# A change to a kernel

A Trainium2 kernel in raw Bass. Each change is traced through the code before it is run; then its result is given, and at the end why.

## The inputs

From the reference program:

~~~python
D_MODEL = 1024
BATCH = 1
SEQ = 512
DEPTH = 1
N_META = 16
ATT_HEADS = 8
ATT_KV_HEADS = 2
ATT_HEAD_DIM = 64
ATT_REP = ATT_HEADS // ATT_KV_HEADS
WINDOW = 128
BLOCK = 128
GLA_HEADS = 4
GLA_DK = 64
GLA_DV = 128
GLA_RANK = 16
GLA_TAU = 16.0
GLA_CHUNK = 64
N_DIR = 2
ATT_WIDTH = ATT_HEADS * ATT_HEAD_DIM
ATT_KV_WIDTH = ATT_KV_HEADS * ATT_HEAD_DIM
GLA_QK_WIDTH = GLA_HEADS * GLA_DK
GLA_WIDTH = GLA_HEADS * GLA_DV
MIX_WIDTH = ATT_WIDTH + GLA_WIDTH
PROJ_WIDTHS = (ATT_WIDTH, ATT_KV_WIDTH, ATT_KV_WIDTH, GLA_QK_WIDTH, GLA_QK_WIDTH, GLA_WIDTH, GLA_WIDTH, N_DIR * GLA_RANK)
IN_WIDTH = sum(PROJ_WIDTHS)
SPLIT_POINTS = tuple(int(v) for v in np.cumsum(PROJ_WIDTHS)[:-1])
D_FF = 2816
LN_EPS = 1e-5
DN_ALPHA = (2.0 * DEPTH) ** 0.25
DN_BETA = (8.0 * DEPTH) ** -0.25
kernel_name = "hymba_swa_gla_macaron_deepnorm_encoder"
_drawn_inputs = setup_inputs
def setup_inputs(seed: int = 0) -> dict:
    key = jax.random.key(seed)
    ks = jax.random.split(key, 24)
    nrm = jax.random.normal
    f32 = jnp.float32
    def gain(k, shape):
        return 1.0 + 0.02 * nrm(k, shape, f32)
    def small(k, shape, s=0.02):
        return s * nrm(k, shape, f32)
    return {
        'x': nrm(ks[0], (BATCH, SEQ, D_MODEL), f32),
        'meta_tokens': nrm(ks[1], (N_META, D_MODEL), f32),
        'ln_in_g': gain(ks[2], (D_MODEL,)),
        'ln_in_b': small(ks[3], (D_MODEL,)),
        'ffn1_ln_g': gain(ks[4], (DEPTH, D_MODEL)),
        'ffn1_ln_b': small(ks[5], (DEPTH, D_MODEL)),
        'ffn1_w_gate': nrm(ks[6], (DEPTH, D_MODEL, D_FF), f32) * D_MODEL ** -0.5,
        'ffn1_w_up': nrm(ks[7], (DEPTH, D_MODEL, D_FF), f32) * D_MODEL ** -0.5,
        'ffn1_w_down': nrm(ks[8], (DEPTH, D_FF, D_MODEL), f32) * (D_FF ** -0.5 * DN_BETA),
        'w_in': nrm(ks[9], (DEPTH, D_MODEL, IN_WIDTH), f32) * D_MODEL ** -0.5,
        'attn_sink': small(ks[10], (DEPTH, ATT_HEADS), 0.5),
        'gla_gate_w2': nrm(ks[11], (DEPTH, N_DIR, GLA_RANK, GLA_QK_WIDTH), f32) * GLA_RANK ** -0.5,
        'gla_gate_b': small(ks[12], (DEPTH, N_DIR, GLA_QK_WIDTH), 0.1),
        'gla_norm_g': gain(ks[13], (DEPTH, GLA_DV)),
        'w_out': nrm(ks[14], (DEPTH, MIX_WIDTH, D_MODEL), f32) * (MIX_WIDTH ** -0.5 * DN_BETA),
        'mix_ln_g': gain(ks[15], (DEPTH, D_MODEL)),
        'mix_ln_b': small(ks[16], (DEPTH, D_MODEL)),
        'ffn2_w_gate': nrm(ks[17], (DEPTH, D_MODEL, D_FF), f32) * D_MODEL ** -0.5,
        'ffn2_w_up': nrm(ks[18], (DEPTH, D_MODEL, D_FF), f32) * D_MODEL ** -0.5,
        'ffn2_w_down': nrm(ks[19], (DEPTH, D_FF, D_MODEL), f32) * (D_FF ** -0.5 * DN_BETA),
        'ffn2_ln_g': gain(ks[20], (DEPTH, D_MODEL)),
        'ffn2_ln_b': small(ks[21], (DEPTH, D_MODEL)),
    }
def setup_inputs(seed=0):
    import zlib
    import numpy as np
    out = dict(_drawn_inputs(seed))
    spreads = {}
    factors = {'attn_sink': 25.626,
     'gla_gate_b': 6.229,
     'gla_norm_g': 23.912,
     'mix_ln_g': 2.828,
     'mix_ln_b': 2.817,
     'ffn2_ln_g': 8.71,
     'ffn2_ln_b': 8.111}
    for name, (base, spread) in spreads.items():
        noise = np.random.default_rng([zlib.crc32(name.encode()), seed]).standard_normal(out[name].shape)
        drawn = base * np.exp(spread * noise) if base else spread * noise
        out[name] = __import__('jax').numpy.asarray(drawn.astype(out[name].dtype))
    for name, factor in factors.items():
        out[name] = (out[name] * factor).astype(out[name].dtype)
    return out
~~~

## The kernel

This version passes the check below. Parts that the changes do not touch are left out, as marked.

~~~python
import itertools
from contextlib import ExitStack
import numpy as np
import concourse.bass as bass
from concourse import mybir
F32 = mybir.dt.float32
F16 = mybir.dt.float16
I32 = mybir.dt.int32
ALU = mybir.AluOpType
ACT = mybir.ActivationFunctionType
AX = mybir.AxisListType
LARGEST = bass.bass_isa.ReduceOp.max
P = 128
D_MODEL, SEQ, N_META = 1024, 512, 16
T = SEQ + N_META
HALF = T // 2
KD = D_MODEL // P
D_FF = 2816
KF = D_FF // P
# ... lines 20 to 26 left out
CH = 88
NCH = T // CH
# ... lines 29 to 33 left out
SINK_COL = N_META
KEYS = T + 1
# ... lines 36 to 43 left out
N_GU, N_DN = KF, KD
IN_COLS = [N_DIR * RANK + 2 * P] + [2 * P] * 8
N_IN, N_OUT = len(IN_COLS), KD // 2
GU = [0, N_GU + N_DN + N_IN + N_OUT]
DN = [GU[0] + N_GU, GU[1] + N_GU]
IN0 = DN[0] + N_DN
OUT0 = IN0 + N_IN
GU_COLS = 2 * KD * P
DN_COLS = KF * P
OUT_COLS = KD * 2 * P
SLOT = DN_COLS
N_CONST = 5
N_TOK = SEQ // P
PRODUCTS = ((0, 0), (1, 0), (0, 1))
EXP_MASK = 0x7F800000
# ... lines 59 to 71 stand in the diff
def slopes():
    return [2.0 ** (-8.0 * (i + 1) / HEADS) for i in range(HEADS)]
def build(nc, x_in, meta_in, params, rel_in, head_in, ident_in, masks_in, reset_in, w2_in,
          gate, up, down, w_in, w_out, out):
    with ExitStack() as ctx:
        def sb(name, shape, dt=F32):
            return ctx.enter_context(nc.sbuf_tensor(name, shape, dt))
        def sem(name):
            return ctx.enter_context(nc.semaphore(name))
        PS = ctx.enter_context(nc.psum_tensor("PS", [P, 8, 512], F32))
        H = sb("H", [P, KD, T])
        X = sb("X", [P, KD, T])
        xs = sb("xs", [P, 2, KD, T], F16)
        stage = sb("stage", [P, 2, SLOT])
        wsp = sb("wsp", [P, 2, 2, SLOT], F16)
        big = sb("big", [P, (KF + 2) * T])
        hid = big[:, :].rearrange("p (m t) -> p m t", m=KF + 2)
        hid_s = big[:, :].bitcast(F16).rearrange("p (m s t) -> p m s t", m=KF + 2, s=2)
# ... lines 90 to 93 left out
        cmax = sb("cmax", [P, 2])
# ... lines 95 to 109 left out
        hmax = sb("hmax", [P, KF])
# ... lines 111 to 120 left out
        eps = sb("eps", [P, 2])
# ... lines 122 to 124 left out
        reset = sb("reset", [P, T])
        w2 = sb("w2", [N_DIR * RANK, N_DIR, PAIRS * P])
        rel = sb("rel", [P, S_MID + S_END])
        head = sb("head", [P, REP + HEADS])
# ... lines 129 to 135 stand in the diff
                 "X": [X[:, :, :].rearrange("p k t -> p (k t)"), 0, KD * T]}
        def part(pool, shape):
            buf, start, size = pools[pool]
            n = int(np.prod(shape[1:]))
# ... lines 140 to 155 left out
        gqT = part("X", [P, PAIRS, T])
        gkT = part("X", [P, PAIRS, T])
        V = part("X", [P, PAIRS, N_DIR, T])
# ... lines 159 to 171 left out
        pools["X"][1] = 0
        pools["big"][1] = mark_gv
        PT = [part(pool, [P, GROUPS, 4, REP * BLOCK]) for pool in ("X", "big")]
# ... lines 175 to 177 left out
        pools["X"][1] = 0
        o_squares, o_rms = [[part(pool, [P, 2, T]) for pool in ("X", "arena")] for _ in range(2)]
# ... lines 180 to 187 left out
        x_tok = X[:, :, :].rearrange("p k t -> p (k t)")[:, 0:N_TOK * D_MODEL].rearrange("p (i d) -> p i d", i=N_TOK)
# ... lines 189 to 192 left out
        SUM, MEAN, VAR, ROOT = range(4)
        META = N_TOK
# ... lines 195 to 222 left out
        w_loaded = [sem(f"w_loaded{i}") for i in range(2)]
# ... lines 224 to 232 left out
        warmed = sem("warmed")
# ... lines 234 to 236 left out
        w_max = sem("w_max")
# ... lines 238 to 323 left out
        def w_view(slot, part, kt, cols):
            return wsp[:, slot, part, 0:kt * cols].rearrange("p (k n) -> p k n", k=kt)
        Z = N_DIR * RANK
# ... lines 327 to 333 left out
        def unit_keys(n):
            blocks = [b for b in (n - 1, n, n + 1) if 0 <= b < NB]
            lo, hi = SINK_COL + 1 + BLOCK * blocks[0], SINK_COL + 1 + BLOCK * (blocks[-1] + 1)
            runs = [(0, hi)] if blocks[0] == 0 else [(0, SINK_COL + 1), (lo, hi)]
# ... lines 338 to 340 left out
        def chunk(ap, c):
            return ap[..., CH * c:CH * (c + 1)]
        def unit_cols(u):
            return sum(hi - lo for lo, hi in unit_keys(UNITS[u][0])[0])
# ... lines 345 to 347 left out
        def token_half(L, h):
            if L < 2:
                return slice(h * HALF, (h + 1) * HALF)
            return slice(N_META + h * SEQ // 2, N_META + (h + 1) * SEQ // 2)
# ... lines 352 to 355 left out
        def ln_cols(L):
            return slice(0 if L < 2 else N_META, T)
# ... lines 358 to 369 left out
        def _(sp):
            def load_gu(f, m, slot):
                sp.dma_start(stage[:, slot, 0:KD * P], gate[f][m]).then_inc(w_loaded[slot], 16)
                sp.dma_start(stage[:, slot, KD * P:GU_COLS], up[f][m]).then_inc(w_loaded[slot], 16)
            def load_halves(src, slot, cols):
                h = cols // 2
                sp.dma_start(stage[:, slot, 0:h], src[:, 0:h]).then_inc(w_loaded[slot], 16)
                sp.dma_start(stage[:, slot, h:cols], src[:, h:cols]).then_inc(w_loaded[slot], 16)
# ... lines 378 to 382 left out
            for f in range(2):
                for m in range(2):
                    if f:
                        sp.wait_ge(w_ready, GU[f] + m - 1)
                        load_gu(f, m, (GU[f] + m) % 2)
                with sp.Fori(0, (N_GU - 2) // 2) as i:
                    for t in range(2):
                        sp.wait_ge(w_ready, GU[f] + 1 + t + 2 * i)
                        load_gu(f, 2 * i + 2 + t, (GU[f] + t) % 2)
                with sp.Fori(0, N_DN // 2) as i:
                    for t in range(2):
                        sp.wait_ge(w_ready, DN[f] - 1 + t + 2 * i)
                        load_halves(down[f][2 * i + t], (DN[f] + t) % 2, DN_COLS)
                if f == 0:
                    for n in range(N_IN):
                        sp.wait_ge(w_ready, IN0 + n - 1)
                        load_halves(w_in[n], (IN0 + n) % 2, KD * IN_COLS[n])
# ... lines 400 to 407 left out
        def _(pe):
# ... lines 409 to 412 left out
            def layer_norm(L):
                for h in range(2):
                    pe.wait_ge(*((res_half, L) if h == 0 else (res_done, 2 + KD * L)))
                    nc.tensor.matmul(PS[:, ln_bank(L, 0, h), 0:ln_width(L)], ones[:, :], X[:, KD - 1, token_half(L, h)],
# ... lines 417 to 445 left out
            def gu_tile(c, slot, m, s, f, first=False):
                pe.wait_ge(w_ready, c + 1)
                pe.wait_ge(hid_done, KF * f + m + 1)
# ... lines 449 to 472 left out
            def res_tile(late, r, s, w, src, kt, k_sem=None, k0=0, norm=None, split_at=None, before_b=None):
                pe.wait_ge(res_done, r + 1)
                for k in range(kt):
# ... lines 476 to 481 left out
                    if k_sem is not None:
# ... lines 483 to 490 left out
                mm.then_inc(res_ready if split_at is None else res_ready_b, 1)
            def ffn(f):
# ... lines 493 to 501 left out
                pe.wait_ge(hid_done, 2 + KF * (f + 1) - 1)
# ... lines 503 to 510 left out
            def first_proj_tiles():
                pe.wait_ge(w_ready, IN0 + 1)
# ... lines 513 to 524 left out
            def proj_start(n):
                pe.wait_ge(w_ready, IN0 + TILES[n][2] + 1)
# ... lines 527 to 546 left out
            def proj_half(n, part):
                kind = TILES[n][0]
                if kind == "ak":
                    pe.wait_ge(w_ready, IN0 + N_IN)
                    pe.wait_ge(proj_done, n + 1 + part)
                    mm = proj_products(n, PS[:, 1 - part, 0:HALF], (P, part * HALF, (part + 1) * HALF), False)
                elif kind == "av":
                    pe.wait_ge(proj_done, n + 2)
                    for t in range(2 * part, 2 * part + 2):
                        lo = N_META + BLOCK * t
# ... lines 557 to 578 left out
            def gla_keys(j, n):
# ... lines 580 to 589 left out
                for s in range(2):
                    for d in range(N_DIR):
                        mm = nc.tensor.transpose(PS[0:CH, 6 + i % 2, (2 * s + d) * P:(2 * s + d + 1) * P],
                                                 chunk(k_ex[j][:, d, :], 2 * n + s), ident[:, :])
# ... lines 594 to 607 left out
            def a_scores(j, c):
# ... lines 609 to 615 left out
                for d in range(N_DIR):
                    for a in range(2):
                        rows = slice(DK * a, DK * (a + 1))
                        mm = nc.tensor.matmul(PS[0:CH, 2 + a, d * CH:(d + 1) * CH],
                                              chunk(k_in[j][rows, d, :], c), chunk(q_in[j][rows, d, :], c),
                                              start=True, stop=True)
                mm.then_inc(a_ready, 1)
            def outputs(j, c):
# ... lines 624 to 632 left out
                for a in range(2):
                    rows = slice(DK * a, DK * (a + 1))
# ... lines 635 to 638 left out
                    for d in dirs:
                        step = c if d == 0 else NCH - 1 - c
                        mm = nc.tensor.matmul(dst, state[j][rows, d, step, :], chunk(q_ex[j][rows, d, :], c),
# ... lines 642 to 732 left out
            def att_scores(u):
# ... lines 734 to 740 left out
                for g in range(GROUPS):
                    rows = slice(DH * g, DH * (g + 1))
# ... lines 743 to 745 left out
                    for lo, hi in runs:
                        mm = nc.tensor.matmul(dst[:, col:col + hi - lo], q, kT[rows, lo:hi], start=True, stop=True)
                        col += hi - lo
                mm.then_inc(s_ready, 1)
            def att_transposes(u):
                n, j = UNITS[u]
                _, blocks = unit_keys(n)
                for g in range(GROUPS):
# ... lines 754 to 762 left out
                    for b, lo in enumerate([0] + [SINK_COL + 1 + BLOCK * b for b in range(len(blocks))]):
                        mm = nc.tensor.transpose(PS[:, 4 + i % 3, b * P:(b + 1) * P], p[:, lo:lo + P], ident[:, :])
# ... lines 765 to 831 left out
        def _(act):
# ... lines 833 to 835 left out
            def square(L, h, k):
# ... lines 837 to 840 left out
                nc.scalar.activation(squares[:, n % 4, 0:ln_width(L)], X[:, k, token_half(L, h)], ACT.Square).then_inc(squared, 1)
            def tok_square(i):
                act.wait_ge(tok_mean, i + 1)
                nc.scalar.activation(tok_scratch[:, i, :], x_tok[:, i, :], ACT.Square, bias=tok(MEAN, i),
                                     accum_out=tok(VAR, i)).then_inc(tok_sq, 1)
            def tok_root(i):
                act.wait_ge(tok_sq, i + 1)
                nc.scalar.activation(tok(ROOT, i), tok(VAR, i), ACT.Sqrt, bias=eps[:, 0:1],
                                     scale=1.0 / D_MODEL).then_inc(tok_std, 1)
            def start_tokens():
                act.wait_ge(ready0, 6)
                nc.scalar.activation(warm[:, 1:2], eps[:, 0:1], ACT.Sqrt).then_inc(warmed, 1)
                act.wait_ge(meta_mean, 1)
                nc.scalar.activation(tok_scratch[:, META, 0:P], meta_x, ACT.Square, bias=tok(MEAN, META),
                                     accum_out=tok(VAR, META)).then_inc(meta_sq, 1)
# ... lines 856 to 858 left out
                nc.scalar.activation(tok(ROOT, META), PS[:, 3, P + 1:P + 2], ACT.Sqrt, bias=eps[:, 0:1]).then_inc(meta_std, 1)
# ... lines 860 to 862 left out
                nc.scalar.activation(tok_scratch[:, N_TOK + 1, :], x_tok[:, 2, :], ACT.Copy, accum_out=tok(SUM, 2)).then_inc(tok_sum_2, 1)
                tok_square(2)
                tok_root(2)
                split_hi(0, 0, GU_COLS)
# ... lines 867 to 870 left out
                for k in range(KD):
                    if k == 5:
                        split_hi(GU[0] + 1, 1, GU_COLS)
                    x = PS[:, 4 + k % 4, 0:SEQ]
                    act.wait_ge(tok_turned, k + 1)
                    nc.scalar.activation(xs[:, 0, k, N_META:T], x, ACT.Identity, scale=par_s[:, C_G[0] + k:C_G[0] + k + 1],
                                         bias=par_s[:, C_B[0] + k:C_B[0] + k + 1]).then_inc(x_hi, 1)
                    if k % 2 == 0:
# ... lines 879 to 884 stand in the diff
                    act.wait_ge(sq_added, ln_step(L, h, KD))
                    nc.scalar.activation(std[:, token_half(L, h)], PS[:, ln_bank(L, 1, h), 0:ln_width(L)], ACT.Sqrt,
                                         bias=eps[:, 1:2]).then_inc(std_ready, 1)
                t = ln_cols(L)
                for k in range(KD):
                    if chunk is not None and k == KD // 2:
                        split_hi(*chunk)
                    x = X[:, k, t]
                    act.wait_ge(normed, ln_late(L, k) + 1)
                    if L < 3:
                        nc.scalar.activation(xs[:, 0, k, t], x, ACT.Identity, scale=par_s[:, C_G[L] + k:C_G[L] + k + 1],
                                             bias=par_s[:, C_B[L] + k:C_B[L] + k + 1]).then_inc(x_hi, 1)
                    nc.scalar.activation(H[:, k, t], x, ACT.Identity, scale=par[:, C_G[L] + k:C_G[L] + k + 1],
                                         bias=par[:, C_B[L] + k:C_B[L] + k + 1]).then_inc(h_ready, 1)
            def split_hi(c, slot, cols):
                act.wait_ge(w_scale, 4 * c + 3)
                nc.scalar.activation(wsp[:, slot, 0, 0:cols], stage[:, slot, 0:cols], ACT.Copy,
                                     scale=wscale[:, slot:slot + 1]).then_inc(w_hi, 1)
            def silu_tile(c, slot, m, s, f):
                act.wait_ge(gu_ready, KF * f + m + 1)
                act.wait_ge(out_scale, c + 1)
                nc.scalar.activation(tokens(f, tmp_a[:, s, :]), acc(f, 4 * s), ACT.Silu,
                                     scale=oscale[:, slot:slot + 1]).then_inc(silu_ready, 1)
            def ffn(f):
                for m in range(2):
                    c = GU[f] + m
# ... lines 911 to 917 stand in the diff
                        silu_tile(c, slot, 2 * i + 2 + t, t, f)
                def hidden_hi(first, last):
                    for m in range(first, last):
                        i = HID[f] if m < KF_A else HID_B[f]
                        if m in (0, KF_A):
                            act.wait_ge(h_step, 4 * i + 3)
                            act.wait_ge(hid_done, 2 + KF * f + (KF_A if m == 0 else KF))
                        if m >= 2:
# ... lines 926 to 946 stand in the diff
                        act.wait_ge(res_ready_b, KD * f + q)
                        split_hi(c, c % 2, DN_COLS if q < N_DN - 1 else KD * IN_COLS[0])
            def proj_out(n):
                kind, i, c, _ = TILES[n]
                bank = 2 * (n % 2) if n < GG else n % 2
                slot = (IN0 + c) % 2
# ... lines 953 to 956 left out
                act.wait_ge(out_scale, IN0 + c + 1)
                if kind == "z":
                    last = out(halves(zT), pair(bank, Z))
                elif kind == "g":
                    last = out(sg[:, i, N_META:T], PS[:, bank, 0:SEQ], ACT.Silu)
                elif kind == "gv":
                    last = out(gv[:, i % NCH, 2 * P * (i // NCH):2 * P * (i // NCH + 1)], PS[0:CH, bank, 0:2 * P])
                elif kind == "aq":
                    act.wait_ge(q_scale, i + 1)
                    back = qscale[:, i:i + 1]
                    last = out(qT[:, i, N_META:T], PS[:, bank, 0:SEQ])
                elif kind == "ak":
                    out(kT[:, 0:N_META], PS[:, 1, 0:N_META])
                    out(kT[:, N_META + 1:HALF + 1], PS[:, 1, N_META:HALF])
                    last = out(kT[:, HALF + 1:KEYS], PS[:, 0, 0:HALF])
                elif kind == "av":
                    out(av[:, 1:NB + 1, :], PS[:, 0, :].rearrange("p (t n) -> p t n", n=P))
                    last = out(av[0:N_META, 0, :], PS[0:N_META, 1, 0:P])
                else:
                    last = out(halves({"gq": gqT, "gk": gkT}[kind][:, i, :]), pair(bank))
                last.then_inc(proj_done, 1)
            def gates_abs(q):
                act.wait_ge(gate_ready, q + 1)
                bank = 6 if q == 1 else 4
                nc.scalar.activation(halves(tmp_a[:, q % 2, :]), pair(bank), ACT.Abs,
# ... lines 982 to 1010 left out
            def outputs_out(j, c):
                n = j * NCH + c
                act.wait_ge(o_ready, n + 1)
                nc.scalar.activation(chunk(gO[:, 2 * j:2 * j + 2, :], c), PS[:, 4:6, 0:CH], ACT.Copy).then_inc(o_done, 1)
            def projection_hi(i):
                split_hi(IN0 + i, (IN0 + i) % 2, KD * 2 * P)
            def mixer_projections():
# ... lines 1018 to 1081 left out
                split_hi(OUT0, OUT0 % 2, OUT_COLS)
# ... lines 1083 to 1090 left out
            def norm_root(h):
                j, a = divmod(h, 2)
                act.wait_ge(o_ssum, h + 1)
                nc.scalar.activation(o_rms[j][:, a, N_META:T], PS[:, 6 + a, 0:SEQ], ACT.Sqrt,
                                     bias=eps[:, 0:1]).then_inc(o_std, 1)
            def att_exp(u):
                cols = unit_cols(u)
                for g in range(GROUPS):
# ... lines 1099 to 1101 left out
                    nc.scalar.activation(p, p, ACT.Exp, scale=-1.0, bias=smin[:, i:i + 1],
                                         accum_out=ssum[:, i:i + 1]).then_inc(p_exp, 1)
# ... lines 1104 to 1114 left out
            def block_cols(n):
                return slice(N_META + n * BLOCK, N_META + (n + 1) * BLOCK)
# ... lines 1117 to 1133 left out
            layer_norm(1, (IN0 + 1, (IN0 + 1) % 2, KD * 2 * P))
# ... lines 1135 to 1147 left out
            for n in range(N_OUT):
# ... lines 1149 to 1151 left out
                split_hi(c, c % 2, OUT_COLS if n < N_OUT - 1 else GU_COLS)
            layer_norm(2, (GU[1] + 1, (GU[1] + 1) % 2, GU_COLS))
# ... lines 1154 to 1156 left out
        def _(dve):
            def add_tile(L, n):
# ... lines 1159 to 1162 left out
                nc.vector.tensor_tensor(x_sum[:, t], X[:, 0, t] if n == 1 else x_sum[:, t], X[:, n, t], ALU.add).then_inc(x_summed, 1)
            def centre(L, h):
                dve.wait_ge(mean_ready, 2 * (L - 1) + h + 1)
                for k in range(KD):
                    x = X[:, k, token_half(L, h)]
                    nc.vector.tensor_tensor(x, x, PS[:, ln_bank(L, 0, h), 0:ln_width(L)], ALU.subtract).then_inc(centred, 1)
# ... lines 1169 to 1175 stand in the diff
                    dve.wait_ge(h_ready, ln_late(L, k) + 1)
                    nc.vector.scalar_tensor_tensor(xs[:, 1, k, t], H[:, k, t], xscale[:, L:L + 1],
                                                   xs[:, 0, k, t], ALU.mult, ALU.subtract).then_inc(x_ready, 1)
                for h in range(2):
# ... lines 1180 to 1185 stand in the diff
                    nc.vector.tensor_tensor(X[:, k, t], X[:, k, t], rstd[:, t], ALU.mult).then_inc(normed, 1)
                    if k >= 2 and L < 3:
                        split_lo(k - 2)
# ... lines 1189 to 1196 left out
                nc.vector.tensor_scalar(scale.bitcast(I32), neg, (2 * 127 + EXP_TOP) * EXP_ONE, None, ALU.add).then_inc(signal, 1)
                nc.vector.tensor_scalar(inv.bitcast(I32), neg, -1.0, -EXP_TOP * EXP_ONE, ALU.mult, ALU.add).then_inc(signal, 1)
            def hidden_max(f, m):
                nc.vector.tensor_reduce(hmax[:, :].unsqueeze(2)[:, m, :], hid[:, m + 2, ln_cols(2 * f)], AX.X, ALU.max,
                                        apply_absolute_value=True).then_inc(h_max, 1)
            def chunk_max(c, slot, half_c, cols, tile=None, f=0):
                one = slice(slot, slot + 1)
                if tile is not None:
                    dve.wait_ge(hid_done, 2 + KF * f + tile + 1)
                dve.wait_ge(w_loaded[slot], 32 * half_c + 32)
                nc.vector.tensor_reduce(cmax[:, one], stage[:, slot, 0:cols], AX.X, ALU.max,
                                        apply_absolute_value=True).then_inc(w_max, 1)
                if tile is not None:
                    hidden_max(f, tile)
            def split(c, slot, cols, xf=None, used=None):
                chunk_scale(c, slot, xf, used)
                chunk_lo(c, slot, cols)
            def chunk_scale(c, slot, xf=None, used=None):
                one = slice(slot, slot + 1)
                dve.wait_ge(w_all, c + 1)
                scale_of(call[:, one], cexp[:, one], cneg[:, one], wscale[:, one], winv[:, one], w_scale, 4 * c)
                if used is not None:
                    dve.wait_ge(proj_done, used)
                if xf is not None:
                    out_scale_of(c, slot, xf)
            def chunk_lo(c, slot, cols):
                one = slice(slot, slot + 1)
                dve.wait_ge(w_hi, c + 1)
                nc.vector.scalar_tensor_tensor(wsp[:, slot, 1, 0:cols], stage[:, slot, 0:cols], wscale[:, one],
                                               wsp[:, slot, 0, 0:cols], ALU.mult, ALU.subtract).then_inc(w_ready, 1)
# ... lines 1227 to 1230 left out
            def hidden_tile(m, slot, s, f):
                dve.wait_ge(silu_ready, KF * f + m + 1)
                nc.vector.scalar_tensor_tensor(tokens(f, hid[:, m + 2, :]), acc(f, 4 * s + 2), oscale[:, slot:slot + 1],
                                               tokens(f, tmp_a[:, s, :]), ALU.mult, ALU.mult).then_inc(hid_done, 1)
            def residual_tile(n, s, r, slot, L, r_b=None):
                last = n == KD - 1
                dve.wait_ge(res_ready, r + 1)
                late = L > 1
                def add(bank, scale, to):
                    if not last:
                        nc.vector.scalar_tensor_tensor(tokens(late, X[:, n, :]), acc(late, bank), scale, tokens(late, to[:, n, :]),
                                                       ALU.mult, ALU.add).then_inc(res_done, 1)
                        return
                    for h in range(2):
                        t = token_half(L, h)
                        nc.vector.scalar_tensor_tensor(X[:, n, t], acc_half(late, bank, h), scale, to[:, n, t],
                                                       ALU.mult, ALU.add).then_inc(res_half if h == 0 else res_done, 1)
                if r_b is None:
                    add(2 * s, oscale[:, slot:slot + 1], H)
                else:
                    nc.vector.scalar_tensor_tensor(tokens(late, X[:, n, :]), acc(late, 2 * s), oscale[:, slot:slot + 1],
# ... lines 1252 to 1254 left out
                    add(4 + 2 * s, oscale_b[:, slot:slot + 1], X)
                if 0 < n < KD - 1:
                    add_tile(L, n)
            def back_scale(i, share):
                one = slice(i, i + 1)
                dve.wait_ge(h_all, i + 1)
                scale_of(hall[:, one], hexp[:, one], hneg[:, one], hscale[:, one], hinv[:, one], h_step, 4 * i)
                dve.wait_ge(h_step, 4 * i + 4)
                nc.vector.tensor_scalar(xinv[:, XF_FOUND + i:XF_FOUND + i + 1], hinv[:, one], share, None, ALU.mult).then_inc(xf_done, 1)
            def ffn(f):
                def step(m):
                    c = GU[f] + m
                    last = m == KF - 1
                    cols = DN_COLS if last else GU_COLS
                    if m:
                        chunk_max(c + 1, (c + 1) % 2, (c + 1) // 2, cols, m - 1, f)
                        split(c + 1, (c + 1) % 2, cols, None if last else XF_GU[f])
                    else:
                        chunk_lo(c + 1, (c + 1) % 2, cols)
                    hidden_tile(m, c % 2, m % 2, f)
                def largest_hidden(i, first, last, reductions):
                    dve.wait_ge(h_max, (KF + 2) * f + last + reductions)
                    nc.vector.tensor_reduce(hm[:, i:i + 1], hmax[:, first:last], AX.X, ALU.max).then_inc(h_max, 1)
                def written_max(m):
                    dve.wait_ge(hid_done, 2 + KF * f + m + 1)
                    hidden_max(f, m)
                def hidden_lo(first, last):
                    for m in range(first, last):
                        i = HID[f] if m < KF_A else HID_B[f]
                        dve.wait_ge(hs_hi, KF * f + m + 1)
                        t = ln_cols(2 * f)
                        nc.vector.scalar_tensor_tensor(hid_s[:, m, 1, t], hid[:, m + 2, t], hscale[:, i:i + 1], hid_s[:, m, 0, t],
# ... lines 1287 to 1330 stand in the diff
                    c = DN[f] + q
                    out_scale_of(c, c % 2, XF_FOUND + HID[f])
                    nc.vector.tensor_tensor(oscale_b[:, c % 2:c % 2 + 1], winv[:, c % 2:c % 2 + 1],
                                            xinv[:, XF_FOUND + HID_B[f]:XF_FOUND + HID_B[f] + 1],
                                            ALU.mult).then_inc(out_scale_b, 1)
                    if 0 < q < N_DN - 1 or q and f == 0:
                        cols, xf = (DN_COLS, None) if q < N_DN - 1 else (KD * IN_COLS[0], XF_IN)
                        chunk_max(c + 1, (c + 1) % 2, (c + 1) // 2, cols)
# ... lines 1339 to 1421 left out
            def projection_max(i):
                chunk_max(IN0 + i, (IN0 + i) % 2, (IN0 + i) // 2, KD * 2 * P)
            def projection_scale(i):
                c = IN0 + i
                if i == N_IN:
                    chunk_scale(c, c % 2)
                    return
                chunk_scale(c, c % 2, XF_INQ if i in (1, 6, 7) else XF_IN, 2 + LAST_OF[i - 2] + 1)
# ... lines 1430 to 1434 left out
            def projection_lo(i):
                chunk_lo(IN0 + i, (IN0 + i) % 2, KD * 2 * P)
# ... lines 1437 to 1515 left out
            def gate_bound():
                dve.wait_ge(proj_done, 2 + GG + G_HEADS)
                for h in range(G_HEADS):
                    nc.vector.tensor_reduce(mmax[:, h:h + 1], sg[:, h, N_META:T], AX.X, ALU.max,
                                            apply_absolute_value=True).then_inc(m_part, 1)
                nc.vector.tensor_reduce(mbound[:, 0:1], par[:, C_NORM:C_NORM + 1], AX.X, ALU.max,
                                        apply_absolute_value=True).then_inc(m_part, 1)
                dve.wait_ge(m_part, G_HEADS + 1)
                nc.vector.tensor_reduce(mbound[:, 1:2], mmax[:, 0:G_HEADS], AX.X, ALU.max).then_inc(m_part, 1)
# ... lines 1525 to 1527 left out
            def value_bound():
                dve.wait_ge(proj_done, 2 + len(TILES))
                nc.vector.tensor_reduce(mmax[:, G_HEADS:G_HEADS + 1], av[:, 1:NB + 1, :], AX.XY, ALU.max,
                                        apply_absolute_value=True).then_inc(m_part, 1)
                nc.vector.tensor_reduce(mmax[0:N_META, G_HEADS + 1:G_HEADS + 2], av[0:N_META, 0, :], AX.X, ALU.max,
                                        apply_absolute_value=True).then_inc(m_part, 1)
                dve.wait_ge(m_part, G_HEADS + 5)
                nc.vector.tensor_reduce(mbound[:, 3:4], mmax[:, G_HEADS:G_HEADS + 2], AX.X, ALU.max).then_inc(m_part, 1)
                dve.wait_ge(m_part, G_HEADS + 6)
                nc.vector.tensor_tensor(hm[:, MIX:MIX + 1], mbound[:, 2:3], mbound[:, 3:4], ALU.max).then_inc(m_max, 1)
            def norm_step(n):
                h, step = divmod(n, NORM_STEPS)
                o, rms = gO[:, h, N_META:T], o_rms[h // 2][:, h % 2, N_META:T]
                if step == 0:
                    dve.wait_ge(o_sq, h + 1)
                    nc.vector.tensor_tensor(o, o, sg[:, h, N_META:T], ALU.mult).then_inc(o_gated, 1)
                elif step < 5:
                    dve.wait_ge(o_std, h + 1)
                    q = rms[:, (step - 1) * (SEQ // 4):step * (SEQ // 4)]
# ... lines 1547 to 1551 left out
            def att_max(u):
# ... lines 1553 to 1557 left out
                for g in range(GROUPS):
# ... lines 1559 to 1567 left out
                    nc.vector.tensor_tensor_reduce(out=score_buf(i)[:, 0:cols], in0=PS[:, 2 * (u % 2) + g, 0:cols], in1=bias, scale=-slope,
                                                   scalar=-NEG, op0=ALU.add, op1=ALU.min,
                                                   accum_out=smin[:, i:i + 1]).then_inc(s_max, 1)
# ... lines 1571 to 1580 left out
            def att_out_lo(n):
                t = slice(N_META + n * BLOCK, N_META + (n + 1) * BLOCK)
# ... lines 1583 to 1589 left out
            def layer_norm_scales():
                dve.wait_ge(par_loaded, 16)
                nc.vector.tensor_reduce(bmax[:, :], par[:, 0:48].rearrange("p (v k) -> p v k", k=KD), AX.X, ALU.max,
                                        apply_absolute_value=True).then_inc(b_max, 1)
# ... lines 1594 to 1609 left out
            def tok_total(i):
                dve.wait_ge(x_loaded[i], 16)
                nc.vector.tensor_reduce(tok(SUM, i), x_tok[:, i, :], AX.X, ALU.add).then_inc(tok_sum, 1)
# ... lines 1613 to 1646 left out
            nc.vector.tensor_reduce(tok(SUM, META), meta_x, AX.X, ALU.add).then_inc(meta_sum, 1)
# ... lines 1648 to 1656 left out
            chunk_max(0, 0, 0, GU_COLS)
# ... lines 1658 to 1660 left out
            chunk_scale(0, 0, XF_GU[0])
            meta_affine()
            tok_norm(2)
            chunk_lo(0, 0, GU_COLS)
# ... lines 1665 to 1668 left out
            for k in range(KD):
                tok_affine(k)
                tok_lo(k)
                if k == 1:
                    chunk_max(1, 1, 0, GU_COLS)
# ... lines 1674 to 1680 stand in the diff
            nc.vector.tensor_copy(rel_1[:, :], rel[:, :]).then_inc(rel_copied, 1)
            att_max(0)
            att_max(1)
# ... lines 1684 to 1700 left out
            for n in range(N_OUT):
                c = OUT0 + n
                out_scale_of(c, c % 2, XF_FOUND + MIX)
                last = n == N_OUT - 1
                cols = GU_COLS if last else OUT_COLS
                chunk_max(c + 1, (c + 1) % 2, (c + 1) // 2, cols)
                chunk_scale(c + 1, (c + 1) % 2, XF_GU[1] if last else None)
                if not last:
# ... lines 1709 to 1717 stand in the diff
        @block.gpsimd
        def _(pool):
            nc.gpsimd.memset(ones[:, :], 1.0 / D_MODEL).then_inc(ready0, 1)
            nc.gpsimd.memset(ones_dv[:, :], 1.0 / DV).then_inc(ready0, 1)
            nc.gpsimd.memset(eps[:, 0:1], EPS).then_inc(ready0, 1)
            nc.gpsimd.memset(eps[:, 1:2], EPS / ALPHA ** 2).then_inc(ready0, 1)
# ... lines 1724 to 1727 left out
            def over_all(c):
                pool.wait_ge(w_max, c + 1)
                nc.gpsimd.partition_all_reduce(call[:, c % 2:c % 2 + 1], cmax[:, c % 2:c % 2 + 1], P, LARGEST).then_inc(w_all, 1)
# ... lines 1731 to 1734 left out
            nc.gpsimd.partition_all_reduce(warm[:, 0:1], ones[:, 0:1], P, LARGEST).then_inc(warmed, 1)
            pool.wait_ge(b_max, 1)
            nc.gpsimd.partition_all_reduce(ball[:, :], bmax[:, :], P, LARGEST).then_inc(b_all, 1)
            for f in range(2):
                for c in range(0 if f == 0 else OUT0 + 1, DN[f] + 2):
                    over_all(c)
                    if c == GU[f] + KF_A + 1:
                        over_all_h(HID[f], (KF + 2) * f + KF_A + 1)
                over_all_h(HID_B[f], (KF + 2) * (f + 1))
# ... lines 1744 to 1775 left out
    cols = [v.reshape(KD, P).T for v in (ln_in_g, ln_in_b, ffn1_ln_g, ffn1_ln_b, mix_ln_g, mix_ln_b, ffn2_ln_g, ffn2_ln_b)]
# ... lines 1777 to 1815 left out
~~~

## The check

Each version is built for the chip and then run in the instruction-level simulator with its race detector on. The run must end, and the outputs must be finite and agree with the reference within bounds. A version can fail by a data race, a semaphore race, a deadlock, NaN or inf, wrong values, a read of memory that it has not written, or a refusal by the build. The simulator fills memory that was never written with NaN and refuses most reads of bytes that still belong to an earlier tile.

## Change 1, to the kernel above

~~~diff
--- before.py
+++ after.py
@@ -59,13 +59,11 @@
 EXP_ONE = float(1 << 23)
 EXP_TOP = 14
 XF_GU, XF_IN, XF_INQ, XF_FOUND = [0, 2], 1, 3, 4
-KF_A = KF - 3
+KF_A = KF - 6
 HID, HID_B, MIX = [0, 3], [1, 4], 2
 N_FOUND = 5
 N_XF = XF_FOUND + N_FOUND
 N_SUM = KD - 2
-HI_STEPS = [5, 7, 11, 15]
-LO_STEPS = [3, 5, 5, 9, 9, 15]
 NORM_SUMS = [0, 2]
 NORM_STEPS = 6
 B_STEPS = 9
@@ -129,7 +127,7 @@
         sinks = sb("sinks", [P, HEADS])
         qscale = sb("qscale", [P, REP])
         credit = sb("credit", [1, 6])
-        warm = sb("warm", [P, 2])
+        warm = sb("warm", [P, 5])
         tok_stat = sb("tok_stat", [P, 4, N_TOK + 1])
         arena = sb("arena", [P, 9616])
         pools = {"big": [big, 0, (KF + 2) * T], "arena": [arena, 0, 9616],
@@ -879,6 +877,7 @@
                         nc.scalar.activation(H[:, k, N_META:T], x, ACT.Identity, scale=par[:, C_G[0] + k:C_G[0] + k + 1],
                                              bias=par[:, C_B[0] + k:C_B[0] + k + 1]).then_inc(h_in, 1)
             def layer_norm(L, chunk=None):
+                nc.scalar.activation(warm[:, L + 1:L + 2], eps[:, 1:2], ACT.Sqrt).then_inc(warmed, 1)
                 for h in range(2):
                     for k in range(KD):
                         square(L, h, k)
@@ -911,7 +910,7 @@
                     if m:
                         split_hi(c + 1, (c + 1) % 2, GU_COLS)
                     silu_tile(c, c % 2, m, m, f)
-                with act.Fori(0, (N_GU - 6) // 2) as i:
+                with act.Fori(0, (KF_A - 2) // 2) as i:
                     for t in range(2):
                         c, slot = GU[f] + 2 + t + 2 * i, (GU[f] + t) % 2
                         split_hi(c + 1, 1 - slot, GU_COLS)
@@ -926,21 +925,36 @@
                             act.wait_ge(hs_ready, KF * f + m - 1)
                         nc.scalar.activation(hid_s[:, m, 0, ln_cols(2 * f)], hid[:, m + 2, ln_cols(2 * f)], ACT.Copy,
                                              scale=hscale[:, i:i + 1]).then_inc(hs_hi, 1)
-                c = GU[f] + KF - 4
-                split_hi(c + 1, (c + 1) % 2, GU_COLS)
-                silu_tile(c, c % 2, KF - 4, 0, f)
-                split_hi(c + 2, c % 2, GU_COLS)
-                hidden_hi(0, HI_STEPS[0])
-                silu_tile(c + 1, (c + 1) % 2, KF - 3, 1, f)
-                split_hi(c + 3, (c + 1) % 2, GU_COLS)
-                hidden_hi(HI_STEPS[0], HI_STEPS[1])
-                silu_tile(c + 2, c % 2, KF - 2, 0, f)
-                split_hi(c + 4, c % 2, DN_COLS)
-                hidden_hi(HI_STEPS[1], HI_STEPS[2])
-                silu_tile(c + 3, (c + 1) % 2, KF - 1, 1, f)
-                hidden_hi(HI_STEPS[2], HI_STEPS[3])
-                split_hi(c + 5, (c + 1) % 2, DN_COLS)
-                hidden_hi(HI_STEPS[3], KF)
+                def chunk_hi(m):
+                    c = GU[f] + m
+                    split_hi(c, c % 2, GU_COLS if m < KF else DN_COLS)
+                def silu(m):
+                    c = GU[f] + m
+                    silu_tile(c, c % 2, m, m % 2, f)
+                chunk_hi(17)
+                silu(16)
+                hidden_hi(0, 2)
+                chunk_hi(18)
+                hidden_hi(2, 4)
+                silu(17)
+                hidden_hi(4, 5)
+                chunk_hi(19)
+                hidden_hi(5, 7)
+                silu(18)
+                hidden_hi(7, 8)
+                chunk_hi(20)
+                hidden_hi(8, 10)
+                silu(19)
+                hidden_hi(10, 11)
+                chunk_hi(21)
+                hidden_hi(11, 13)
+                silu(20)
+                hidden_hi(13, 14)
+                chunk_hi(KF)
+                hidden_hi(14, KF_A)
+                silu(21)
+                chunk_hi(KF + 1)
+                hidden_hi(KF_A, KF)
                 for q in range(N_DN):
                     c = DN[f] + q + 1
                     if 0 < q < N_DN - 1 or q and f == 0:
@@ -1169,7 +1183,10 @@
             def layer_norm(L, chunk=None):
                 for h in range(2):
                     centre(L, h)
-                if chunk is not None:
+                if L in (1, 2):
+                    c = (IN0, GU[1])[L - 1] + 1
+                    chunk_max(c, c % 2, c // 2, KD * 2 * P)
+                if chunk is not None and L == 0:
                     chunk_scale(*chunk)
                 t = ln_cols(L)
                 def split_lo(k):
@@ -1180,6 +1197,8 @@
                     half = token_half(L, h)
                     dve.wait_ge(std_ready, 2 * (L - 1) + h + 1)
                     nc.vector.reciprocal(rstd[:, half], std[:, half]).then_inc(rstd_ready, 1)
+                if chunk is not None and L:
+                    chunk_scale(*chunk)
                 dve.wait_ge(rstd_ready, 2 * L)
                 for k in range(KD):
                     dve.wait_ge(centred, ln_step(L, 1, k) + 1)
@@ -1287,44 +1306,55 @@
                                                        ALU.mult, ALU.subtract).then_inc(hs_ready, 1)
                 step(0)
                 step(1)
-                with dve.Fori(0, (N_GU - 6) // 2) as i:
+                with dve.Fori(0, (KF_A - 2) // 2) as i:
                     for t in range(2):
                         m, c, slot = 2 + t + 2 * i, GU[f] + 2 + t + 2 * i, (GU[f] + t) % 2
                         chunk_max(c + 1, 1 - slot, (GU[f] + t + 3) // 2 + i, GU_COLS, m - 1, f)
                         split(c + 1, 1 - slot, GU_COLS, XF_GU[f])
                         hidden_tile(m, slot, t, f)
-                step(KF - 4)
-                m, c = KF - 3, GU[f] + KF - 3
-                slot, other = c % 2, (c + 1) % 2
-                chunk_max(c + 1, other, (c + 1) // 2, GU_COLS, m - 1, f)
+                def next_chunk_max(m):
+                    c = GU[f] + m
+                    if m < KF:
+                        chunk_max(c, c % 2, c // 2, GU_COLS, m - 2, f)
+                    else:
+                        chunk_max(c, c % 2, c // 2, DN_COLS)
+                def next_chunk_scale(m):
+                    c = GU[f] + m
+                    chunk_scale(c, c % 2, XF_GU[f] if m < KF else None)
+                def next_chunk_lo(m):
+                    c = GU[f] + m
+                    chunk_lo(c, c % 2, GU_COLS if m < KF else DN_COLS)
+                def hidden(m):
+                    hidden_tile(m, (GU[f] + m) % 2, m % 2, f)
+                next_chunk_max(17)
                 largest_hidden(HID[f], 0, KF_A, 0)
-                chunk_scale(c + 1, other, XF_GU[f])
+                next_chunk_scale(17)
                 back_scale(HID[f], 0.5 / ALPHA)
-                chunk_lo(c + 1, other, GU_COLS)
-                chunk_max(c + 2, slot, (c + 2) // 2, GU_COLS)
-                hidden_lo(0, LO_STEPS[0])
-                hidden_tile(m, slot, 1, f)
-                chunk_scale(c + 2, slot, XF_GU[f])
-                written_max(m)
-                hidden_lo(LO_STEPS[0], LO_STEPS[1])
-                chunk_lo(c + 2, slot, GU_COLS)
-                chunk_max(c + 3, other, (c + 3) // 2, DN_COLS)
-                hidden_lo(LO_STEPS[1], LO_STEPS[2])
-                hidden_tile(m + 1, other, 0, f)
-                chunk_scale(c + 3, other)
-                written_max(m + 1)
-                hidden_lo(LO_STEPS[2], LO_STEPS[3])
-                chunk_lo(c + 3, other, DN_COLS)
-                chunk_max(c + 4, slot, (c + 4) // 2, DN_COLS)
-                hidden_lo(LO_STEPS[3], LO_STEPS[4])
-                hidden_tile(m + 2, slot, 1, f)
-                chunk_scale(c + 4, slot)
-                written_max(m + 2)
+                next_chunk_lo(17)
+                hidden(16)
+                for m in range(18, KF):
+                    lo = 3 * (m - 18)
+                    next_chunk_max(m)
+                    hidden_lo(lo, lo + 1)
+                    next_chunk_scale(m)
+                    hidden_lo(lo + 1, lo + 3)
+                    next_chunk_lo(m)
+                    if m + 1 == KF:
+                        next_chunk_max(KF)
+                    hidden(m - 1)
+                written_max(KF - 2)
+                next_chunk_scale(KF)
+                hidden_lo(12, 14)
+                next_chunk_lo(KF)
+                hidden_lo(14, 15)
+                next_chunk_max(KF + 1)
+                hidden(KF - 1)
+                written_max(KF - 1)
                 largest_hidden(HID_B[f], KF_A, KF, 1)
-                hidden_lo(LO_STEPS[4], LO_STEPS[5])
-                chunk_lo(c + 4, slot, DN_COLS)
-                hidden_lo(LO_STEPS[5], KF_A)
+                next_chunk_scale(KF + 1)
+                hidden_lo(15, KF_A)
                 back_scale(HID_B[f], 0.5 / ALPHA)
+                next_chunk_lo(KF + 1)
                 hidden_lo(KF_A, KF)
                 dve.wait_ge(xf_done, HID_B[f] + 1)
                 for q in range(N_DN):
@@ -1674,7 +1704,6 @@
                 if k == 3:
                     chunk_scale(1, 1, XF_GU[0])
             ffn(0)
-            chunk_max(IN0 + 1, (IN0 + 1) % 2, (IN0 + 1) // 2, KD * 2 * P)
             layer_norm(1, (IN0 + 1, (IN0 + 1) % 2, XF_INQ))
             mixer_projections()
             dve.wait_ge(o_done, PAIRS * NCH)
@@ -1709,9 +1738,9 @@
                     chunk_lo(c + 1, (c + 1) % 2, cols)
                 dve.wait_ge(out_scale, c + 1)
                 for t in range(2):
+                    if last and t:
+                        chunk_lo(c + 1, (c + 1) % 2, cols)
                     residual_tile(2 * n + t, t, KD + 2 * n + t, c % 2, 2)
-            chunk_lo(GU[1], GU[1] % 2, GU_COLS)
-            chunk_max(GU[1] + 1, (GU[1] + 1) % 2, (GU[1] + 1) // 2, GU_COLS)
             layer_norm(2, (GU[1] + 1, (GU[1] + 1) % 2, XF_GU[1]))
             ffn(1)
             layer_norm(3)
~~~

### Trace

1. The hunks in order.
- `KF_A` goes from 19 to 16, and `HI_STEPS` and `LO_STEPS` go. This touches hmax ranges, `hscale` columns and the pool's `GU[f] + KF_A + 1`.
- `warm` grows from 2 to 5 columns.
- ACT `layer_norm` gains a Sqrt into `warm[:, L + 1:L + 2]`, with an increment of `warmed`.
- The ACT Fori count becomes `(KF_A - 2) // 2`, and its tail is rewritten with tiles 16 to 21 and hidden_hi pieces.
- DVE `layer_norm` takes chunk_max of IN0+1 or GU[1]+1 after centring. chunk_scale moves behind the reciprocals.
- The DVE Fori and tail are rewritten (cmax, hmax, wscale, oscale, hid, hid_s).
- chunk_max(IN0+1) before `layer_norm(1)` goes.
- In the output projection, chunk_lo(GU[1]) moves between the last two residual tiles, and the chunk_max after it goes.

2. Constants: KF=22, GU=[0,43], DN=[22,65], IN0=30, OUT0=39. Both Foris run (16-2)//2 = 7 trips. ACT trip 0 does chunk 3, silu 2, chunk 4, silu 3. Trip 6 reaches chunk 16 and silu 15. The tail opens with `chunk_hi(17)`, `silu(16)`. On DVE, trip 6 with t=1 has m=15: chunk_max(16) with hidden_max(14), split(16), hidden_tile(15). `next_chunk_max(17)` then does hidden_max(15). No tile is skipped or doubled.

3. Does h_max still count correctly? After `next_chunk_max(17)`, tiles 0..15 give 16 increments. `largest_hidden(HID[f], 0, KF_A, 0)` waits 24f+16 and makes it 17. The pool's `over_all_h(HID[f], (KF + 2) * f + KF_A + 1)` names 17, right after over_all(17). In the tail, m=18..21 give hidden_max 16..19, and the written_max calls give 20 and 21, so the total is 23. The second largest_hidden waits 22+1 = 23 and makes 24, and the pool names 24. All agree, and for f=1 every number moves by 24.

4. Can ACT and DVE wait on each other in the tail? By hand, with "hi" and "lo" for the hidden pieces:
- DVE scale17 and back_scale need only the pool. ACT chunk_hi(17), silu(16), hi0 and hi1 follow, then DVE lo17 and hidden(16).
- m=18: DVE lo0 needs hi0, which precedes chunk_hi(18). Scale18 releases chunk_hi(18). hi2 needs lo0 and hi3 needs lo1. lo2 needs hi2. hidden(17) needs silu(17), after hi3. This closes.
- m=19: lo3, scale19, lo4 (hi4 needs lo2), lo5 (hi5 follows chunk_hi(19) and needs lo3). silu(18) stands after hi6, which needs lo4. This closes.
- m=20: lo6, scale20, lo7 (hi7 needs lo5), lo8 (hi8 needs lo6). silu(19) stands after hi9, which needs lo7.
- m=21: lo9, scale21, lo10, lo11 (hi11 needs lo9). silu(20) stands after hi12, which needs lo10.
- End: scale22, lo12, lo13 (hi13 needs lo11), chunk_lo22 (chunk_hi(22) follows hi13), lo14, max23, hidden(21). silu(21) stands after hi15, which needs lo13. Then scale23, lo15, back_scale, chunk_lo23, and lo16 to lo21 against hi16 to hi21, each needing the lo two before it.
No cycle exists among ACT, DVE and pool.

5. Do loads keep up? Chunk 22 is loaded after `w_ready` DN-1 = 21, which is chunk 20's lo. That was issued in m=20, before `next_chunk_max(KF)` in m=21. Chunk 23 needs 22, which is chunk 21's lo, and that precedes `next_chunk_max(KF + 1)`. `c // 2` in the w_loaded wait fits two 16-increments per chunk and slot.

6. Is wsp overwritten while TensorE reads it? chunk_hi(m) must follow silu(m-2), whose gu_ready wait shows tile m-2 done. The pairs are 18 after 16, 19 after 17, 20 after 18, 21 after 19, 22 after 20, 23 after 21. chunk_lo follows through w_hi. Closed.

7. oscale: next_chunk_scale(m) overwrites the column read by silu and hidden m-2. `next_chunk_max(m)` waits hid_done for tile m-2 first, and hidden_tile had waited for silu. For 22 and 23 the xf is None, so oscale is untouched until the DN loop, after hidden(21). cmax: max22 follows scale20, and max23 follows scale21, each of which waited for the pool's result.

8. hid_s[m] lies on the bytes of hid[m], which hold tile m-2. hi(m) waits `hs_ready >= KF*f+m-1`, so lo(m-2) is done, and the hidden_max of that tile came earlier on DVE. While hi 0..15 write indices 0..15, hidden tiles 16..21 write indices 18..23, which are disjoint. hi16 and hi17 overwrite tiles 14 and 15 after lo14 and lo15. At m==16 ACT also waits all of hid_done, and `h_step` 4i+3 from back_scale(HID_B). Closed.

9. tmp_a and PSUM sets: m%2 selects both. The TensorE wait `hid_done, KF * f + m + 1` covers tile m-2. For f=1 the weight slot is (43+m)%2, while s stays m%2; the helpers keep these apart. The split point of the down products on TensorE is in left-out lines. The visible wait, hid_done 2+KF(f+1)-1, means tile 20 done, and does not depend on KF_A.

10. Layer norm: chunk_max(31) and chunk_max(44) use KD*2*P = 2048 = GU_COLS. Their loads need w_ready 30 and 43, whose chunks 29 and 42 are split before. Could chunk_scale behind the reciprocals starve ACT? The reciprocals need std_ready, hence squares and sums only. ACT's split_hi at k==4 stands after that Sqrt, and needs normed 0..3, issued after chunk_scale. No cycle. oscale[31%2] was last read for chunk 29 by residual tiles that are past. L=3 passes no chunk and skips both branches.

11. Output projection, n=3: chunk_lo(43) waits w_hi 44, from ACT's split_hi(43). The ACT wait before it is left out. In trips 0..2 chunk_lo stands before both residual tiles of its trip, so the same loop form cannot demand more here, where it stands after the first. w_ready 44 still precedes ffn(1). chunk_max(44) follows scale43 and comes in w_max order.

12. The Sqrt warm-up writes columns 2, 3 and 4 of `warm`, inside 5, and reads eps, which was covered by ACT's ready0 wait. Nothing printed reads those columns. Is `warmed` waited anywhere? Printed lines only increment it, so no wait is shown that the extra increments could satisfy. The growth is 12 bytes per partition. The Trainium skill's ScalarE page on activation table sets makes this a timing matter: a function outside the active set gets a load before it.

13. Values: each half of hidden is scaled by its own maximum (hmax 0:16 and 16:22), and HID and HID_B switch at the same KF_A on ACT and DVE, so the arithmetic stays equivalent.

14. No fault was found. The riskiest access is hid_s[m] over tile m-2 in the hand-woven tail, closed by `act.wait_ge(hs_ready, KF * f + m - 1)`. Next comes the ACT/DVE interleave, closed by the walk in step 4. What remains is left-out users of `warmed` and the left-out TensorE lines. The forecast is that the version passes.

Verdict before the run: it passes the check (chance of passing: 88 in 100).

### Result

The version passed the check. It also gave the right result on a Trainium2 chip.

## Why change 1 passed

A near version deadlocked:

~~~text
DeadlockException: Deadlock detected!
simulate(): machine quiescent with 75 timeline(s) still parked — deadlock:
  core 0 I-4261: parked on SemWait { wait: SyncWait { sync_type: semaphore, id: 161, ant_name: Some("hs_ready"), wait_mode: sem_ge_imm, wait_value: Some(10), wait_reg: None }, receive_overhead_ns: 8 }
  core 0 I-5429: parked on SemWait { wait: SyncWait { sync_type: semaphore, id: 147, ant_name: Some("w_all"), wait_mode: sem_ge_imm, wait_value: Some(24), wait_reg: None }, receive_overhead_ns: 7 }
[cut]
~~~

From that version to this one (the hunks that bear on the fault; 9 others are left out):

~~~diff
--- before.py
+++ after.py
@@ -61,11 +60,9 @@
 EXP_TOP = 14
 XF_GU, XF_IN, XF_INQ, XF_FOUND = [0, 2], 1, 3, 4
-KF_A = KF - 3
+KF_A = KF - 6
 HID, HID_B, MIX = [0, 3], [1, 4], 2
 N_FOUND = 5
 N_XF = XF_FOUND + N_FOUND
 N_SUM = KD - 2
-HI_STEPS = [5, 7, 11, 15]
-LO_STEPS = [3, 5, 5, 9, 9, 15]
 NORM_SUMS = [0, 2]
 NORM_STEPS = 6
@@ -898,8 +896,5 @@
                     nc.scalar.activation(H[:, k, t], x, ACT.Identity, scale=par[:, C_G[L] + k:C_G[L] + k + 1],
                                          bias=par[:, C_B[L] + k:C_B[L] + k + 1]).then_inc(h_ready, 1)
-            def split_hi(c, slot, cols, half_c=None):
-                act.wait_ge(w_loaded[slot], 32 * (c // 2 if half_c is None else half_c) + 32)
-                nc.scalar.activation(wsp[:, slot, 0, 0:cols].bitcast(BF16), stage[:, slot, 0:cols], ACT.Abs,
-                                     accum_out=cmax[:, slot:slot + 1]).then_inc(w_max, 1)
+            def split_hi(c, slot, cols):
                 act.wait_ge(w_scale, 4 * c + 3)
                 nc.scalar.activation(wsp[:, slot, 0, 0:cols], stage[:, slot, 0:cols], ACT.Copy,
@@ -931,19 +926,34 @@
                         nc.scalar.activation(hid_s[:, m, 0, ln_cols(2 * f)], hid[:, m + 2, ln_cols(2 * f)], ACT.Copy,
                                              scale=hscale[:, i:i + 1]).then_inc(hs_hi, 1)
-                c = GU[f] + KF - 4
-                split_hi(c + 1, (c + 1) % 2, GU_COLS)
-                silu_tile(c, c % 2, KF - 4, 0, f)
-                split_hi(c + 2, c % 2, GU_COLS)
-                hidden_hi(0, HI_STEPS[0])
-                silu_tile(c + 1, (c + 1) % 2, KF - 3, 1, f)
-                split_hi(c + 3, (c + 1) % 2, GU_COLS)
-                hidden_hi(HI_STEPS[0], HI_STEPS[1])
-                silu_tile(c + 2, c % 2, KF - 2, 0, f)
-                split_hi(c + 4, c % 2, DN_COLS)
-                hidden_hi(HI_STEPS[1], HI_STEPS[2])
-                silu_tile(c + 3, (c + 1) % 2, KF - 1, 1, f)
-                hidden_hi(HI_STEPS[2], HI_STEPS[3])
-                split_hi(c + 5, (c + 1) % 2, DN_COLS)
-                hidden_hi(HI_STEPS[3], KF)
+                def chunk_hi(m):
+                    c = GU[f] + m
+                    split_hi(c, c % 2, GU_COLS if m < KF else DN_COLS)
+                def silu(m):
+                    c = GU[f] + m
+                    silu_tile(c, c % 2, m, m % 2, f)
+                chunk_hi(17)
+                silu(16)
+                hidden_hi(0, 2)
+                chunk_hi(18)
+                hidden_hi(2, 4)
+                silu(17)
+                hidden_hi(4, 5)
+                chunk_hi(19)
+                hidden_hi(5, 7)
+                silu(18)
+                hidden_hi(7, 8)
+                chunk_hi(20)
+                hidden_hi(8, 10)
+                silu(19)
+                hidden_hi(10, 11)
+                chunk_hi(21)
+                hidden_hi(11, 13)
+                silu(20)
+                hidden_hi(13, 14)
+                chunk_hi(KF)
+                hidden_hi(14, KF_A)
+                silu(21)
+                chunk_hi(KF + 1)
+                hidden_hi(KF_A, KF)
                 for q in range(N_DN):
                     c = DN[f] + q + 1
@@ -1205,6 +1220,10 @@
                                         apply_absolute_value=True).then_inc(h_max, 1)
             def chunk_max(c, slot, half_c, cols, tile=None, f=0):
+                one = slice(slot, slot + 1)
                 if tile is not None:
                     dve.wait_ge(hid_done, 2 + KF * f + tile + 1)
+                dve.wait_ge(w_loaded[slot], 32 * half_c + 32)
+                nc.vector.tensor_reduce(cmax[:, one], stage[:, slot, 0:cols], AX.X, ALU.max,
+                                        apply_absolute_value=True).then_inc(w_max, 1)
                 if tile is not None:
                     hidden_max(f, tile)
@@ -1294,36 +1313,47 @@
                         split(c + 1, 1 - slot, GU_COLS, XF_GU[f])
                         hidden_tile(m, slot, t, f)
-                step(KF - 4)
-                m, c = KF - 3, GU[f] + KF - 3
-                slot, other = c % 2, (c + 1) % 2
-                chunk_max(c + 1, other, (c + 1) // 2, GU_COLS, m - 1, f)
+                def next_chunk_max(m):
+                    c = GU[f] + m
+                    if m < KF:
+                        chunk_max(c, c % 2, c // 2, GU_COLS, m - 2, f)
+                    else:
+                        chunk_max(c, c % 2, c // 2, DN_COLS)
+                def next_chunk_scale(m):
+                    c = GU[f] + m
+                    chunk_scale(c, c % 2, XF_GU[f] if m < KF else None)
+                def next_chunk_lo(m):
+                    c = GU[f] + m
+                    chunk_lo(c, c % 2, GU_COLS if m < KF else DN_COLS)
+                def hidden(m):
+                    hidden_tile(m, (GU[f] + m) % 2, m % 2, f)
+                next_chunk_max(17)
                 largest_hidden(HID[f], 0, KF_A, 0)
-                chunk_scale(c + 1, other, XF_GU[f])
+                next_chunk_scale(17)
                 back_scale(HID[f], 0.5 / ALPHA)
-                chunk_lo(c + 1, other, GU_COLS)
-                chunk_max(c + 2, slot, (c + 2) // 2, GU_COLS)
-                hidden_lo(0, LO_STEPS[0])
-                hidden_tile(m, slot, 1, f)
-                chunk_scale(c + 2, slot, XF_GU[f])
-                written_max(m)
-                hidden_lo(LO_STEPS[0], LO_STEPS[1])
-                chunk_lo(c + 2, slot, GU_COLS)
-                chunk_max(c + 3, other, (c + 3) // 2, DN_COLS)
-                hidden_lo(LO_STEPS[1], LO_STEPS[2])
-                hidden_tile(m + 1, other, 0, f)
-                chunk_scale(c + 3, other)
-                written_max(m + 1)
-                hidden_lo(LO_STEPS[2], LO_STEPS[3])
-                chunk_lo(c + 3, other, DN_COLS)
-                chunk_max(c + 4, slot, (c + 4) // 2, DN_COLS)
-                hidden_lo(LO_STEPS[3], LO_STEPS[4])
-                hidden_tile(m + 2, slot, 1, f)
-                chunk_scale(c + 4, slot)
-                written_max(m + 2)
+                next_chunk_lo(17)
+                hidden(16)
+                for m in range(18, KF):
+                    lo = 3 * (m - 18)
+                    next_chunk_max(m)
+                    hidden_lo(lo, lo + 1)
+                    next_chunk_scale(m)
+                    hidden_lo(lo + 1, lo + 3)
+                    next_chunk_lo(m)
+                    if m + 1 == KF:
+                        next_chunk_max(KF)
+                    hidden(m - 1)
+                written_max(KF - 2)
+                next_chunk_scale(KF)
+                hidden_lo(12, 14)
+                next_chunk_lo(KF)
+                hidden_lo(14, 15)
+                next_chunk_max(KF + 1)
+                hidden(KF - 1)
+                written_max(KF - 1)
                 largest_hidden(HID_B[f], KF_A, KF, 1)
-                hidden_lo(LO_STEPS[4], LO_STEPS[5])
-                chunk_lo(c + 4, slot, DN_COLS)
-                hidden_lo(LO_STEPS[5], KF_A)
+                next_chunk_scale(KF + 1)
+                hidden_lo(15, KF_A)
                 back_scale(HID_B[f], 0.5 / ALPHA)
+                next_chunk_lo(KF + 1)
                 hidden_lo(KF_A, KF)
                 dve.wait_ge(xf_done, HID_B[f] + 1)
~~~

The version holds because each wait in the rewritten tail is met by something issued earlier. The weakest point is the weave of hidden and chunk steps. ACT's `hidden_hi(m)` needs `hs_ready` at m-1 for f=0, and DVE's `chunk_scale(c)` needs `w_all` at c+1.

The near version's message fits a cycle at exactly those waits, though it names no engine, so the engines are likely. `hs_ready` 10 is ACT at m=11, the first piece of `hidden_hi(HI_STEPS[2], HI_STEPS[3])`. `w_all` 24 is DVE in `chunk_scale(c + 4, slot)` for chunk 23, after `hidden_lo` pieces 0 to 8 only, so `hs_ready` stands at 9. Piece 9 lies behind that scale. Pool's `over_all(23)` needs `w_max` 24, and there the increment came from ACT's own `split_hi(c + 5, ...)`, queued behind the parked piece.

Here `chunk_max` makes the maximum on DVE, and `next_chunk_max(KF + 1)` stands before `next_chunk_scale(KF + 1)`, so the `w_max` increment behind `w_all` 24 is DVE's own, issued ahead of the scale, and not one queued behind a parked ACT piece. The starting kernel has the same old steps and was protected by the same DVE `tensor_reduce`. It passed the check, so the old steps hold when the maximum is made on DVE. The new order also puts pieces 0 to 14 before that scale; that order with the maximum made on ACT is not run. The deciding rule, a wait whose only increment sits behind it in a cycle, comes from the code and the message.

The trace in hindsight. The forecast was right. Step 4 decided it: its walk pairs nearly every `hi` with the `lo` two before it. It leaves out hi10 with lo8 and hi14 with lo12, which the code also closes, and it names only max23 among DVE's maxima; the code shows each of them ahead of its scale. Recounted, `h_max` reaches 17, 23 and 24, and the loads for chunks 22 and 23 wait for `w_ready` 21 and 22. Step 11 argued from "the same loop form", although the ACT wait before the last `split_hi` there is left out. Step 12 could not see who waits on `warmed`, and step 9 could not see the split point of the down products. The pass in the simulator, and the right result on the chip, show no failure from these three in those runs.

To carry over. When the maximum or scale of a weight chunk is interleaved with a two-behind handshake between two engines, find for each scale wait which engine's queue produces the maximum, and check that it does not sit behind a handshake piece whose own wait is met only by something the scaling engine issues after that scale.
